# A change to a kernel

A Trainium2 kernel in raw Bass. Each change is traced through the code before it is run; then its result is given, and at the end why.

## The inputs

From the reference program:

~~~python
D_MODEL = 1024
BATCH = 1
SEQ = 256
DEPTH = 2
GRID_W = 64
CTX_LEN = 256
N_EVEN = (DEPTH + 1) // 2
N_ODD = DEPTH // 2
HEAD_DIM = 64
ATTN_HEADS = 8
KV_HEADS = 2
GQA_GROUP = ATTN_HEADS // KV_HEADS
WINDOW = 128
ATTN_BLOCK = 128
ROPE_BASE = 10000.0
GMLP_GROUPS = 8
GMLP_DIM = 64
CHUNK = 128
Q_W = ATTN_HEADS * HEAD_DIM
KV_W = KV_HEADS * HEAD_DIM
A_W = GMLP_GROUPS * GMLP_DIM
IN_W = Q_W + 2 * KV_W + 2 * A_W
MIX_W = Q_W + A_W
POOL_WINDOWS = (2, 4, 8, 16)
POOL_GROUPS = 4
POOL_DIM = D_MODEL // POOL_GROUPS
PEER_HEADS = 8
PEER_NKEYS = 128
PEER_EXPERTS = PEER_NKEYS * PEER_NKEYS
PEER_TOPK = 16
PEER_DKEY = 256
PEER_DHALF = PEER_DKEY // 2
PEER_BLOCK = 128
N_MOD = 6
EPS = 1e-6
DEPTH_2 = 1
NSA_HEADS = 8
NSA_KV_GROUPS = 2
NSA_HEADS_PER_GROUP = NSA_HEADS // NSA_KV_GROUPS
NSA_HEAD_DIM = 64
CMP_BLOCK = 32
CMP_STRIDE = 16
CMP_RATIO = CMP_BLOCK // CMP_STRIDE
CMP_HIDDEN = 256
SLC_BLOCK = 64
SLC_TOPK = 16
WINDOW_2 = 512
Q_BLOCK = 128
GLA_HEADS = 4
GLA_KEY_DIM = 64
def setup_inputs(seed=0):
    out = dict(first_inputs(seed))
    for name, value in second_inputs(seed + 1).items():
        if name != "x":
            out[name + "_2"] = value
    return out
def setup_inputs(seed=0):
    import zlib
    import numpy as np
    out = dict(_drawn_inputs(seed))
    spreads = {}
    factors = {'attn_sink': 8.0,
     'gmlp_b_s': 3.473,
     'pool_scale': 3.291,
     'cmp_pos_k_2': 64.0,
     'cmp_b1_k_2': 64.0,
     'cmp_b2_k_2': 64.0,
     'cmp_pos_v_2': 31.231,
     'cmp_b1_v_2': 28.04,
     'cmp_b2_v_2': 28.212,
     'gla_norm_g_2': 7.335,
     'b_grp_2': 28.96,
     'b_exp_2': 14.339,
     'g_final_2': 8.439,
     'cmp_w1_k_2': 3.696,
     'cmp_w2_k_2': 3.507,
     'g_ffn_2': 4.641}
    for name, (base, spread) in spreads.items():
        noise = np.random.default_rng([zlib.crc32(name.encode()), seed]).standard_normal(out[name].shape)
        drawn = base * np.exp(spread * noise) if base else spread * noise
        out[name] = __import__('jax').numpy.asarray(drawn.astype(out[name].dtype))
    for name, factor in factors.items():
        out[name] = (out[name] * factor).astype(out[name].dtype)
    return out
~~~

## The kernel

This version passes the check below. Parts that the changes do not touch are left out, as marked.

~~~python
from contextlib import ExitStack
import concourse.bass as bass
import numpy as np
from concourse import mybir
F32 = mybir.dt.float32
U32 = mybir.dt.uint32
I32 = mybir.dt.int32
ALU = mybir.AluOpType
ACT = mybir.ActivationFunctionType
AX = mybir.AxisListType.X
P = 128
T = 256
NT = T // P
D = 1024
KT = D // P
# ... lines 16 to 20 left out
PICKS = 128
# ... lines 22 to 37 left out
COL_AT, COL_W = offsets([
# ... lines 39 to 43 left out
NORMS = ["n1_0", "nctx", "n2_0", "n1_1", "n2_1", "nf1", "nmix", "nffn", "nf2"]
# ... lines 45 to 54 left out
DEALT = {"mod_w_0": CHUNKS_512, "mod_w_1": CHUNKS_512, "attn_in_w": INC, "attn_out_w": CHUNKS_512[0:2],
         "peer_w_q_0": CHUNKS_512[0:4], "peer_w_q_1": CHUNKS_512[0:4], "pool_w": [(0, 256)], "w_in_2": ZC,
         "cmp_w1_k_2": [(0, 256)], "cmp_w1_v_2": [(0, 256)], "w_proj_nsa_2": [(0, D)], "w_proj_gla_2": [(0, D)],
         "w_out_2": CHUNKS_512[0:2]}
Z_ORDER = (1, 0, 2, 3, 4, 5, 6, 7, 8, 9)
Z_TILES = [(1, 0), (0, 0), (1, 1), (0, 1)] + [(c, t) for c in Z_ORDER[2:] for t in range(NT)]
Z_BANK = (4, 5, 6, 7, 4, 5, 6, 7) + 8 * (6,) + (4, 5, 2, 3)
def z_tiles_to(c):
    return Z_TILES.index((c, NT - 1)) + 1
def rooted(tag, t):
    together = NORMS[0:2]
# ... lines 66 to 71 stand in the diff
    return 4 * TURNS.index(tag) + n
OPERANDS = {"tq1": 2, "pctx": 2, "tk1": 1, "ppool": 8, "tkc": 2, "th1": 1, "tq2": 4, "tgla": 3, "tkd": 2, "tgo": 2}
SHADOW = 4
STEPS = 15
ROWS = 18
LATE = (10, 11)
TOTALS = [{SHADOW + 1 + c: c for c in range(10)}, {SHADOW + 3: 10, SHADOW + 4: 11}]
QUERY = [(0, 0), (1, 0), (0, 1), (1, 1), (2, 0), (3, 0), (2, 1), (3, 1)]
QUARTERS = {1: [(2, 0), (2, 1)], 2: [(2, 2), (2, 3)]}
QUARTERS.update({3 + 13 * i // 10: [(3 + i // 4, i % 4)] for i in range(20)})
# ... lines 82 to 84 left out
PER = 2
GROUPS = PICKS * NT // PER
# ... lines 87 to 91 left out
def slot_free(l, n):
    return GROUPS * l + users(place_of(n), n)[-1] // PER + 1
def operand(tag, n):
    names = list(OPERANDS)
    return sum(OPERANDS[name] for name in names[:names.index(tag)]) + n
# ... lines 97 to 145 left out
def program(nc, a, out):
    ctx = ExitStack()
    with ctx:
# ... lines 149 to 154 left out
        S = Sems()
        const = sb("const", [P, CONST_W])
        cols = sb("cols", [P, COL_W])
        rows = sb("rows", [P, ROW_W])
        gvec = sb("gvec", [P, 2, D])
        ring = sb("ring", [P, RING, SLOT])
# ... lines 161 to 164 left out
        stat = sb("stat", [P, 64])
# ... lines 166 to 186 left out
        def col(name):
            at, n = COL_AT[name]
            return cols[:, at:at + n]
# ... lines 190 to 221 left out
        cwin = own[:, 0:504].rearrange("p (k n) -> p k n", k=KT)
# ... lines 223 to 228 left out
        idx_all = pe_(NT, PICKS).bitcast(U32)
        lone = [G_arena[:, 2 * i:2 * i + 2].rearrange("p a b -> p (a b)").rearrange("p (k n) -> p k n", k=KT) for i in range(2)]
        gate = pe_(NT, PICKS)
        act = pe_(NT, PICKS)
# ... lines 233 to 257 left out
        def dealt(name, c, k=KT):
            chunks = DEALT[name]
            at = k * sum(n for _, n in chunks[:c])
            return a[name][:, at:at + k * chunks[c][1]].rearrange("p (k n) -> p k n", k=k)
        loads, slots, freed, wat = [], [], [], {}
        turn = list(range(RING))
        def enter(load, used, k=None):
            turn.append(turn.pop(0 if k is None else turn.index(k)))
# ... lines 266 to 268 left out
        def stream(tag, aps, used, places=None):
            wat[tag] = len(loads)
            for c, ap in enumerate(aps):
                enter(ap, used(c), places and places[c])
        lent = {}
        def lend(l):
            lent[l] = turn[0:2]
            for _ in range(2):
                enter(None, ("up_used", GROUPS * (l + 1)))
            for k in lent[l]:
                turn.remove(k)
        def regain(l, at):
            turn[at:at] = lent[l]
        stream("mod0", [dealt("mod_w_0", c) for c in FIRST], lambda i: ("modp", i + 1))
        stream("in1", [dealt("attn_in_w", c) for c in range(4)],
               lambda c: (("pin1", 2), ("operands", operand("pctx", 2)), ("pin1", 6), ("pin1", 8))[c])
        def mod_row(r):
            return dealt("mod_w_0", 4 + r) if r < 8 else dealt("mod_w_1", r - 8)
        def query_used(l):
            return lambda c: ("pq", query_no(l, QUERY.index((c, 1))))
        stream("rows", [mod_row(r) for r in range(15)], lambda r: ("modp", 4 + r + 1), (0, 0, 1, 0, 1, 0, 2, 1, 0, 2, 1, 0, 3, 2, 1))
        stream("out1", [dealt("attn_out_w", c) for c in range(2)], lambda c: ("pout1", 3 + c), (0, 3))
        stream("wq0", [dealt("peer_w_q_0", 0)], query_used(0), (2,))
        stream("row_last", [mod_row(15)], lambda r: ("modp", 4 + 15 + 1), (1,))
        stream("wq0_more", [dealt("peer_w_q_0", c) for c in (1, 2)], lambda i: query_used(0)(i + 1), (1, 0))
# ... lines 294 to 300 stand in the diff
        stream("wq1_last", [dealt("peer_w_q_1", 3)], lambda c: query_used(1)(3))
        stream("in2", [dealt("w_in_2", c) for c in Z_ORDER[0:2]], lambda i: ("pin2", i + 3))
        regain(1, 0)
        stream("in2_third", [dealt("w_in_2", c) for c in Z_ORDER[2:3]], lambda i: ("pin2", 2 * i + 6))
        stream("w1k", [dealt("cmp_w1_k_2", 0, 16)], lambda c: ("hid", 1))
        stream("w1v", [dealt("cmp_w1_v_2", 0, 16)], lambda c: ("hid", 1))
        stream("in2_fill", [dealt("w_in_2", c) for c in Z_ORDER[3:8]], lambda i: ("pin2", 2 * i + 8))
        stream("nsa", [dealt("w_proj_nsa_2", 0, 4)], lambda c: ("branch", 4))
        stream("in2_last", [dealt("w_in_2", c) for c in Z_ORDER[8:10]], lambda i: ("pin2", 2 * i + 18))
        stream("gla", [dealt("w_proj_gla_2", 0, 4)], lambda c: ("branch", 8))
        stream("out2", [dealt("w_out_2", c) for c in range(2)], lambda c: ("pout2", c + 3), (2, 1))
        def query_load(l, c):
            if c == 3:
                return wat[f"wq{l}_last"]
            return wat["wq0_more"] + c - 1 if l == 0 and c else wat[f"wq{l}"] + c
        def row_load(r):
            return wat["rows"] + r if r < 15 else wat["row_last"]
        def z_load(c):
            i = Z_ORDER.index(c)
            for tag, first in (("in2_last", 8), ("in2_fill", 3), ("in2_third", 2), ("in2", 0)):
                if i >= first:
                    return wat[tag] + i - first
        def slot(i):
            _, k, n = loads[i].shape
# ... lines 325 to 333 left out
        def wait_gathered(eng, l, n):
            k = place_of(n)
            eng.wait_ge(S[f"gathered{k}"], 16 * (l * len(users(k, PICKS * NT)) + len(users(k, n)) + 1))
        g_landed = [S[f"g_landed{i}"] for i in range(2)]
        def wait_gain(eng, name):
            i = G_NAMES.index(name)
# ... lines 340 to 420 left out
        def _(sp):
            def load_mod_bias():
                for c in range(4):
                    sp.dma_start(modb[32 * c:32 * c + 1], a["mod_b"][0:1, 512 * c:512 * c + 512]).then_inc(S["in_modb"], 16)
            def load_gain(i):
                if i >= 2:
                    sp.wait_ge(S["gain_used"], i - 1)
                sp.dma_start(gvec[:, i % 2, :], a["gains"][i:i + 1, :].to_broadcast([P, D])).then_inc(g_landed[i % 2], 16)
            def load_weight(i):
                earlier = [j for j in range(i) if slots[j] == slots[i]]
                if earlier:
                    sem, value = freed[earlier[-1]]
                    sp.wait_ge(S[sem], value)
                sp.dma_start(slot(i), loads[i]).then_inc(w_landed[slots[i]], 16)
# ... lines 435 to 438 left out
            sp.dma_start(cols[:, 0:16], a["cols"][:, 0:16]).then_inc(S["in_c"], 16)
            sp.dma_start(const[:, 0:288], a["const"][:, 0:288]).then_inc(S["in_ident"], 16)
            sp.dma_start(x[:, :, :], a["x"].rearrange("(t p) d -> p t d", p=P)).then_inc(S["in_x"], 16)
# ... lines 442 to 446 left out
            sp.dma_start(ctxn, a["ctx"].rearrange("(t p) d -> p t d", p=P)).then_inc(S["in_ctx"], 16)
# ... lines 448 to 450 left out
            sp.dma_start(const[:, 288:band_at], a["const"][:, 288:band_at]).then_inc(S["in_const"], 16)
            sp.wait_ge(S["cB"], 1)
            sp.dma_start(mbias[0:8], a["mod_b"][0, 2048:6144].rearrange("(r n) -> r n", r=8)).then_inc(S["in_mbias"], 16)
            sp.dma_start(mbias[8:20], a["mod_b"][1, :].rearrange("(r n) -> r n", r=12)).then_inc(S["in_mbias"], 16)
            load_weight(wat["in1"] + 2)
            load_weight(wat["in1"] + 3)
            sp.dma_start(cols[:, 16:COL_W], a["cols"][:, 16:COL_W]).then_inc(S["in_cols"], 16)
            sp.dma_start(rows[:, 0:8], a["rows"][:, 0:8].to_broadcast([P, 8])).then_inc(S["in_rows"], 16)
            sp.dma_start(posi[:, :], a["pos3"]).then_inc(S["in_pos"], 16)
# ... lines 460 to 463 left out
            load_weights("row_last", 1)
            sp.wait_ge(S["turned"], turned("tcat", 4))
            for i in range(2):
                sp.dma_start(lone[i], mod_row(16 + i)).then_inc(S[f"lone_landed{i}"], 16)
            load_weights("wq0_more", 2)
            sp.wait_ge(S["rows_made"], 2)
            sp.dma_start(const[:, band_at:CONST_W], a["const"][:, band_at:CONST_W]).then_inc(S["in_const"], 16)
            load_weights("wq0_last", 1)
            sp.wait_ge(S["idx_ready"], 9)
# ... lines 473 to 481 stand in the diff
                load_weight(wat["wq1"] + c)
            load_weights("wq1_last", 1)
            sp.wait_ge(S["idx_ready"], 18)
            load_gain(5)
            load_gain(6)
            wait_gathered(sp, 1, PICKS * NT - 1)
            load_weights("in2", 2)
            load_weights("in2_third", 1)
            load_weights("w1k", 1)
            sp.dma_start(rows[:, 8:ROW_W], a["rows"][:, 8:ROW_W].to_broadcast([P, ROW_W - 8])).then_inc(S["in_rows"], 16)
            load_weights("w1v", 1)
            load_weights("in2_fill", 5)
            load_weights("nsa", 1)
            load_gain(7)
            load_weights("in2_last", 2)
            load_weights("gla", 1)
            load_weights("out2", 2)
            load_gain(8)
            def load_expert(i, j, k):
                w = ("w_gate_2", "w_up_2", "w_down_2")[j]
                sp.dma_start(w_moe[3 * k + j], a[w][2 * i + k]).then_inc(moe_landed[3 * k + j], 16)
            sp.wait_ge(S["branch"], 4)
            load_expert(0, 0, 1)
            sp.wait_ge(S["branch"], 8)
            load_expert(0, 0, 0)
            sp.wait_ge(S["zy"], 4)
            load_expert(0, 1, 1)
            load_expert(0, 2, 1)
            sp.wait_ge(S["pout2"], 4)
            load_expert(0, 1, 0)
            load_expert(0, 2, 0)
            for i in range(1, PAIRS):
                for j in range(3):
                    for k in range(2):
                        sp.wait_ge(S[("moe_g", "moe_u", "moe_y")[j]], 8 * i)
                        load_expert(i, j, k)
            for t in range(NT):
                sp.wait_ge(S["out_ready"], t + 1)
                sp.dma_start(out[P * t:P * t + P, :], h[:, t]).then_inc(S["stored"], 16)
            sp.wait_ge(S["stored"], 16 * NT)
        @block.gpsimd
        def _(pool):
            for l in range(2):
                for n in range(PICKS * NT):
                    t, at = n // PICKS, n % PICKS
                    if n == 0:
                        pool.wait_ge(S["idx_ready"], 9 * l + 1)
                    elif n == HEAD:
                        pool.wait_ge(S["idx_ready"], 9 * l + 2)
                    elif n % (2 * HEAD) == 0:
                        pool.wait_ge(S["idx_ready"], 9 * l + n // (2 * HEAD) + 2)
                    if users(place_of(n), n):
                        if n % PER == 0:
                            pool.wait_ge(S["up_used"], slot_free(l, n))
                    elif n == 4 and l == 0:
                        pool.wait_ge(S["pout1"], 4)
                    elif n == 2 * EARLY_SLOTS:
                        pool.wait_ge(S["pq"], query_no(l, QUERY.index((0, 1))))
                    elif n == 0:
                        pool.wait_ge(S["modp"], 4 + 18 + 2 * l)
                        if l:
                            pool.wait_ge(S["up_used"], GROUPS * l)
# ... lines 544 to 548 left out
        def _(act_):
            link = Chain(act_, S["act_chain"])
            def evac(tag, dsts, banks, before=0):
                for k, (dst, src) in enumerate(zip(dsts, banks)):
                    if tag in OPERANDS:
                        act_.wait_ge(S["operands"], operand(tag, k + 1))
                    else:
                        act_.wait_ge(S[tag], before + k + 1)
                    act_.activation(dst, src, ACT.Copy).then_inc(S["operands_ev" if tag in OPERANDS else tag + "_ev"], 1)
            def norm(tag, src, junk):
                for t in range(NT):
                    act_.activation(junk[:, t], src[:, t], ACT.Square, accum_out=stat[:, t:t + 1]).then_inc(S["norm_sum"], 1)
                norm_root(tag)
            def norm_root(tag):
                act_.wait_ge(S["norm_mean"], rooted(tag, 0))
                act_.activation(stat[:, 4:6], stat[:, 2:4], ACT.Sqrt).then_inc(S["norm_root"], 1)
            def tile_sum(src, junk, t):
                act_.activation(junk[:, t], src[:, t], ACT.Square, accum_out=stat[:, t:t + 1]).then_inc(S["norm_sum"], 1)
            def tile_root(tag, t):
                act_.wait_ge(S["norm_mean"], rooted(tag, t))
                act_.activation(stat[:, 4 + t:5 + t], stat[:, 2 + t:3 + t], ACT.Sqrt).then_inc(S["norm_root"], 1)
            def root_table():
                act_.activation(stat[:, 12:13], ones[:, 0:1], ACT.Sqrt)
            def tile_turned_out(tag, t, dst=hT):
                for half in range(2):
                    g = 2 * t + half
                    act_.wait_ge(S["turned"], turned(tag, g + 1))
                    act_.activation(dst[:, 4 * half:4 * half + 4, P * t:P * t + P],
                                    bank[g][:, :].rearrange("p (k t) -> p k t", k=4), ACT.Copy).then_inc(S["turned_ev"], 1)
            def transposes_out(tag, dst=hT):
                for t in range(NT):
                    tile_turned_out(tag, t, dst)
# ... lines 581 to 584 left out
            act_.activation(cols[:, 0:16], cols[:, 0:16], ACT.Silu).then_inc(S["silu_c"], 1)
# ... lines 586 to 597 left out
            def x_half_out(half):
                for t in range(NT):
                    act_.wait_ge(S["turned"], turned("t1_0", NT * half + t + 1))
                    act_.activation(hT[:, 4 * half:4 * half + 4, P * t:P * t + P],
                                    bank[4 + 2 * t + half][:, :].rearrange("p (k t) -> p k t", k=4), ACT.Copy).then_inc(
# ... lines 603 to 610 left out
            for t in range(NT):
                act_.activation(h[:, t], x[:, t], ACT.Square, accum_out=stat[:, t:t + 1]).then_inc(S["norm_sum"], 1)
            act_.wait_ge(S["norm_mean"], 1)
            act_.activation(stat[:, 4:6], stat[:, 2:4], ACT.Sqrt).then_inc(S["norm_root"], 1)
# ... lines 615 to 664 left out
            def peer(l):
# ... lines 666 to 690 left out
                def gate_out(m, head=1):
                    t, c = m // 4, m % 4
                    part = gate[:, t, 32 * c:32 * c + 32] if m else gate[:, 0, 16 * head:16 * head + 16]
                    act_.wait_ge(S["gate_in"], selections(l, m, head))
                    act_.activation(part, part, ACT.Exp).then_inc(S["gate_exp"], 1)
# ... lines 696 to 706 left out
                if l == 0:
                    tile_root("n2_0", 1)
                query_out(1)
                def weigh(j):
                    t, at = PER * j // PICKS, PER * j % PICKS
                    part = act[:, t, at:at + PER]
                    act_.wait_ge(S["down_used"], GROUPS * l + j + 1)
                    link(act_.activation(part, part, ACT.Gelu_apprx_tanh))
                    if j in (0, 8) or j % HEAD == 0:
                        act_.wait_ge(S["gates"], selections(l, j // HEAD, j // 8))
                    for k in range(at, at + PER):
                        ins = act_.activation(act[:, t, k:k + 1], act[:, t, k:k + 1], ACT.Copy, scale=gate[:, t, k:k + 1])
                    link(ins)
                    if j >= 2:
                        act_.wait_ge(S["up_used"], GROUPS * l + j - 1)
                    for k in range(PER):
                        ins = act_.activation(diag[:, PER * (j % 2) + k], ident, ACT.Copy, scale=act[:, t, at + k:at + k + 1])
                    ins.then_inc(S["diag_made"], 1)
                for j in range(GROUPS):
# ... lines 726 to 742 left out
                    first = ("n1_1", "nf1")[l]
# ... lines 744 to 748 left out
                    if l and (g, i) == (14, 2):
                        act_.wait_ge(S["normed"], normed("nf1", 1))
# ... lines 751 to 759 left out
            tile_root("n1_1", 1)
            for k in range(8):
                act_.wait_ge(S["operands"], operand("ppool", 2 * (k // 2) + 2))
# ... lines 763 to 768 left out
            act_.wait_ge(S["normed"], normed("nf1", 2))
# ... lines 770 to 793 left out
            act_.wait_ge(S["operands"], operand("tq2", 4))
# ... lines 795 to 853 left out
            act_.activation(gt2, gt2, ACT.Exp, scale=-1.0).then_inc(S["gla_a"], 1)
# ... lines 855 to 890 left out
            with act_.If(crowded == 0):
                def tokens(n):
                    for half in range(2):
                        act_.wait_ge(S["x_sel"], n + 1)
                        act_.activation(xs[:, 4 * half:4 * half + 4].rearrange("p a b -> p (a b)"), bank[half][:, :],
# ... lines 896 to 918 left out
            for t in range(NT):
                act_.wait_ge(S["x_moe"], t + 1)
                tile_sum(x, h, t)
                tile_root("nf2", t)
        @block.vector
        def _(v):
            link = Chain(v, S["dve_chain"])
            def bc(ap, axis, n):
                ap = ap.unsqueeze(axis)
# ... lines 928 to 933 stand in the diff
                v.wait_ge(S["norm_root"], rooted(tag, 0))
                link(v.reciprocal(stat[:, 6:8], stat[:, 4:6]))
                for t in range(NT):
                    ins = v.scalar_tensor_tensor(out=dst[:, t], in0=src[:, t], scalar=stat[:, 6 + t:7 + t], in1=scale,
                                                 op0=ALU.mult, op1=ALU.mult)
                    if shift is not None:
                        link(ins)
                        ins = v.tensor_tensor(dst[:, t], dst[:, t], shift, ALU.add)
                    ins.then_inc(S["normed"], 1)
            def tile_mean(tag, t):
                v.wait_ge(S["norm_sum"], normed(tag, t + 1))
                v.tensor_scalar(stat[:, 2 + t:3 + t], stat[:, t:t + 1], 1.0 / D, EPS, ALU.mult, ALU.add).then_inc(S["norm_mean"], 1)
# ... lines 946 to 954 stand in the diff
                v.scalar_tensor_tensor(out=dst[:, t], in0=x[:, t], scalar=stat[:, 6 + t:7 + t], in1=scale,
                                       op0=ALU.mult, op1=ALU.mult).then_inc(S["normed"], 1)
            def add_tile(t, banks, gain, tag, done):
                for c in range(2):
                    v.wait_ge(S[tag], 2 * t + c + 1)
                    part = x[:, t, 512 * c:512 * c + 512]
                    link(v.tensor_tensor(gt[:, c], bank[banks[c]][:, :], gain[:, 512 * c:512 * c + 512], ALU.mult))
                    ins = v.tensor_tensor(part, part, gt[:, c], ALU.add)
                    if c:
# ... lines 964 to 966 left out
            def gain_into(scale, name):
                g = wait_gain(v, name)
                return v.scalar_tensor_tensor(out=scale, in0=scale, scalar=1.0, in1=g, op0=ALU.add, op1=ALU.mult)
            def top16(step, values, indices, scores, rows):
                for r in rows:
                    if step == 0:
                        ins = v.max(values(r)[:, 0:8], scores(r))
                    elif step == 1:
                        ins = v.max_index(indices(r)[:, 0:8], values(r)[:, 0:8], scores(r))
                    elif step == 2:
                        ins = v.match_replace(scores(r), values(r)[:, 0:8], scores(r), NEG)
                    elif step == 3:
# ... lines 979 to 982 left out
            def add_product(dst, products, gain, tag, done):
                for k in range(4):
                    c, t = k // 2, k % 2
                    v.wait_ge(S[tag], k + 1)
                    part = dst[:, t, 512 * c:512 * c + 512]
                    if gain is None:
                        ins = v.tensor_tensor(part, part, products[k][:, :], ALU.add)
                    else:
                        link(v.tensor_tensor(gt[:, k % 2], products[k][:, :], gain[:, 512 * c:512 * c + 512], ALU.mult))
                        ins = v.tensor_tensor(part, part, gt[:, k % 2], ALU.add)
                    if c == 1:
                        ins.then_inc(S[done], 1)
                    else:
                        link(ins)
            link(v.memset(cwin, 0.0))
            link(v.memset(both, 0.0))
            v.memset(mbias, 0.0).then_inc(S["cB"], 1)
            v.wait_ge(S["silu_c"], 1)
# ... lines 1001 to 1008 stand in the diff
            link(v.reciprocal(stat[:, 6:8], stat[:, 4:6]))
            g1 = wait_gain(v, "norm1_0")
            for half in range(2):
                v.wait_ge(S["mod_ev"], 2 * half + 2)
                scale = by_half(mod[:, 1], half)
                link(v.scalar_tensor_tensor(out=scale, in0=scale, scalar=1.0, in1=by_half(g1, half), op0=ALU.add, op1=ALU.mult))
                for t in range(NT):
                    part = by_half(h[:, t], half)
                    link(v.scalar_tensor_tensor(out=part, in0=by_half(x[:, t], half), scalar=stat[:, 6 + t:7 + t], in1=scale,
                                                op0=ALU.mult, op1=ALU.mult))
                    v.tensor_tensor(part, part, by_half(mod[:, 0], half), ALU.add).then_inc(S["normed" if half else "x1_half"], 1)
            rope = cst("rope").rearrange("p (t f) -> p t f", t=NT)
            def rope1(t, n, c0):
                src = proj[:, t, c0:c0 + 128 * n].rearrange("p (j a f) -> p j a f", j=2, a=n)
                dst = qk[:, t, c0:c0 + 128 * n].rearrange("p (a j f) -> p j a f", a=n, j=2)
                tmp = tmp1[:, 0:64 * n].rearrange("p (j a f) -> p j a f", j=2, a=n)
                for axis in range(2):
                    x1, x2 = (src[:, :, :, 32 * axis + 16 * i:32 * axis + 16 * i + 16] for i in range(2))
                    o1, o2 = (dst[:, :, :, 32 * axis + 16 * i:32 * axis + 16 * i + 16] for i in range(2))
# ... lines 1028 to 1040 left out
            v.wait_ge(S["norm_sum"], normed("nctx", NT))
            v.tensor_scalar(stat[:, 2:4], stat[:, 0:2], 1.0 / D, EPS, ALU.mult, ALU.add).then_inc(S["norm_mean"], 1)
            v.wait_ge(S["norm_root"], rooted("nctx", 0))
            link(v.reciprocal(stat[:, 6:8], stat[:, 4:6]))
# ... lines 1045 to 1049 left out
            for t in range(NT):
                link(v.scalar_tensor_tensor(out=ctxn[:, t], in0=ctxn[:, t], scalar=stat[:, 6 + t:7 + t], in1=modc[:, 1],
                                            op0=ALU.mult, op1=ALU.mult))
                v.tensor_tensor(ctxn[:, t], ctxn[:, t], modc[:, 0], ALU.add).then_inc(S["normed"], 1)
            v.wait_ge(S["normed"], normed("nctx", NT))
            v.tensor_copy(stat[:, 8:9], stat[:, 6:7]).then_inc(S["gain_used"], 1)
# ... lines 1056 to 1137 left out
            out1(3)
            gmlp_out()
            v.wait_ge(S["attn_o"], 4)
            v.wait_ge(S["mod_ev"], 16)
            gain_into(mod[:, 4], "norm2_0").then_inc(S["gain_used"], 1)
            v.wait_ge(S["gain_used"], 2)
            def peer(l):
                def start(t):
                    v.wait_ge(S["x_mix"], NT * l + t + 1)
                    tile_mean(f"n2_{l}", t)
# ... lines 1148 to 1153 stand in the diff
                    add_tile(1, (2, 3), mod[:, 2], "py_pool", "x_mix")
                    start(1)
                def top_k(m, step, h0=0, h1=2):
                    t, c = m // 4, m % 4
                    sides, picks = range(2 * h0, 2 * h1), slice(16 * h0, 16 * h1)
                    heads = h1 - h0
                    if step == 0:
                        v.wait_ge(S["ps_ev"], query_no(l, QUERY.index((c, t))) if h1 == 2 else 9 * l + 1)
                    if step < 5:
                        top16(step, lambda r: v16[:, r // 2, r % 2], lambda r: i16[:, r], lambda r: s16[t][:, 4 * c + r], sides)
                    elif step == 5:
# ... lines 1165 to 1168 left out
                    elif step < 11:
                        top16(step - 6, lambda r: bv[:, r], lambda r: bp[:, r], lambda r: cand[:, r], range(h0, h1))
                    elif step == 11:
# ... lines 1172 to 1181 left out
                    elif step < 14:
# ... lines 1183 to 1201 left out
                def down(g):
                    t, hh = g // 8, g % 8
                    for k in range(HEAD):
# ... lines 1205 to 1212 left out
                        if l == 0 and (g, k) == (0, 0):
                            tile_mean("n2_0", 1)
# ... lines 1215 to 1227 left out
                        elif g < BLOCKS - 2 and n % 4 < 3 and n - n // 4 < STEPS:
                            top_k(g // 2 + 1, n - n // 4)
                        if g < BLOCKS - 2 and n == 24:
                            gates(g // 2 + 1)
                def add_experts(t):
                    v.wait_ge(S["up_used"], GROUPS * l + GROUPS // NT * (t + 1))
                    v.wait_ge(S["pq_ev"], query_no(l, 7))
                    if l:
                        v.wait_ge(S["mod_ev"], 16 + 12)
# ... lines 1237 to 1245 stand in the diff
                if l:
                    v.tensor_tensor(mrows2, mrows1, bank[7][:, :], ALU.add).then_inc(S["rows_made"], 1)
                else:
                    v.tensor_tensor(mrows1, bank[7][:, :], mbias, ALU.add).then_inc(S["rows_made"], 1)
                    add_tile(1, (2, 3), mod[:, 2], "pout1", "x_mix")
                for g in range(BLOCKS):
                    down(g)
                    if g == 9:
                        add_experts(0)
                    if l == 0 and g == 12:
                        tile_mean("n1_1", 0)
# ... lines 1257 to 1262 left out
                    if l == 0 and g == 14:
# ... lines 1264 to 1268 left out
                        tile_norm("n1_1", 0, x, h, mod[:, 1], mod[:, 0])
# ... lines 1270 to 1279 left out
            tile_mean("n1_1", 1)
            tile_norm("n1_1", 1, x, h, mod[:, 1], mod[:, 0])
# ... lines 1282 to 1286 left out
            v.wait_ge(S["normed"], normed("nmix", NT))
            v.tensor_copy(stat[:, 8:9], stat[:, 6:7]).then_inc(S["gain_used"], 2)
            posf = stat[:, 12:15]
# ... lines 1290 to 1303 left out
            for part in parts:
                link(v.scalar_tensor_tensor(out=ang, in0=turns, scalar=-float(part), in1=ang, op0=ALU.mult, op1=ALU.add))
# ... lines 1306 to 1309 left out
            def rope2(dst, src, tmp, n, row):
                np_ = src.shape[0]
                j = 2 if src.shape[1] > 64 else 1
                src = src.rearrange("p (j a f) -> p j a f", j=j, a=n)
                dst = dst.rearrange("p (a j f) -> p j a f", j=j, a=n)
                u = tmp.rearrange("p (j a f) -> p j a f", j=j, a=n)
                cos, sin = (bc(bc(trig[0:np_, row, i, :], 1, n), 1, j) for i in range(2))
                link(v.tensor_tensor(u, src[:, :, :, 32:64], sin, ALU.mult))
                link(v.tensor_tensor(dst[:, :, :, 0:32], src[:, :, :, 0:32], cos, ALU.mult))
                link(v.tensor_tensor(dst[:, :, :, 0:32], dst[:, :, :, 0:32], u, ALU.subtract))
                link(v.tensor_tensor(u, src[:, :, :, 32:64], cos, ALU.mult))
                link(v.tensor_tensor(dst[:, :, :, 32:64], src[:, :, :, 0:32], sin, ALU.mult))
                return v.tensor_tensor(dst[:, :, :, 32:64], dst[:, :, :, 32:64], u, ALU.add)
# ... lines 1323 to 1327 left out
            v.wait_ge(S["operands_ev"], operand("tkc", 2))
            X5 = X.rearrange("p v k (g n) -> p v k g n", g=2)
            for kv in range(2):
                pos = col("posk" if kv == 0 else "posv")
                for g in range(2):
                    raw = kdT[:, 2 * kv + g].rearrange("p (n m b) -> p m n b", m=8, b=2)
                    for b in range(2):
                        q = slice(64 * b, 64 * b + 64)
                        for half in range(2):
                            ins = v.tensor_tensor(X5[q, kv, 8 * half:8 * half + 8, g, 0:15], raw[q, :, half:half + 15, b],
                                                  bc(pos[q, 8 * half:8 * half + 8], 2, 15), ALU.add)
# ... lines 1339 to 1368 left out
            v.wait_ge(S["operands_ev"], operand("tq2", 4))
# ... lines 1370 to 1431 left out
            def gated_a(k):
                c, t = k // 2, k % 2
                v.wait_ge(S["branch"], k + 1)
                v.tensor_tensor(zx[:, t, 512 * c:512 * c + 512], bank[4 + k][:, :],
                                z[:, t, Z_MA + 512 * c:Z_MA + 512 * c + 512], ALU.mult).then_inc(S["ya"], 1)
            v.wait_ge(S["operands_ev"], operand("tgla", 3))
# ... lines 1438 to 1526 left out
            for t in range(NT):
                for c in range(2):
                    v.wait_ge(S["branch"], 4 + 2 * t + c + 1)
# ... lines 1530 to 1533 left out
            def add_out2(t, c):
                v.wait_ge(S["pout2"], 2 * t + c + 1)
                part = x[:, t, 512 * c:512 * c + 512]
                return v.tensor_tensor(part, part, bank[4 + 2 * c + t][:, :], ALU.add)
# ... lines 1538 to 1585 left out
            v.wait_ge(S["normed"], normed("nffn", NT))
            v.tensor_copy(stat[:, 8:9], stat[:, 6:7]).then_inc(S["gain_used"], 1)
            router(1)
            def dense_moe():
                v.tensor_copy(stat[:, 8:9], stat[:, 6:7]).then_inc(S["hdn_made"], 2)
                v.tensor_copy(stat[:, 9:10], stat[:, 6:7]).then_inc(S["moe_added"], 4)
                with v.Fori(0, 16) as e:
                    for k in range(2):
# ... lines 1594 to 1597 left out
                        for i in range(4):
                            t, c = i // 2, i % 2
                            v.wait_ge(S["moe_y"], e * 8 + (4 * k + i + 1))
                            part = x[:, t, 512 * c:512 * c + 512]
                            v.scalar_tensor_tensor(out=part, in0=bank[4 + i][:, :], scalar=cmb[:, t].rearrange("p (a b) -> p b a", b=2)[:, k, bass.ds(e, 1)], in1=part,
# ... lines 1603 to 1625 left out
            with v.If(crowded == 0):
# ... lines 1627 to 1643 left out
                for t in range(NT):
                    v.wait_ge(S["combined"], PAIRS + t)
                    for c in range(2):
                        part = x[:, t, 512 * c:512 * c + 512]
                        ins = v.tensor_tensor(part, part, bank[4 + 2 * t + c][:, :], ALU.add)
# ... lines 1649 to 1651 left out
            with v.Else():
                dense_moe()
                v.tensor_copy(stat[:, 8:9], stat[:, 12:13]).then_inc(S["x_moe"], NT)
            g = wait_gain(v, "final_2")
            for t in range(NT):
                tile_mean("nf2", t)
                v.wait_ge(S["norm_root"], rooted("nf2", t))
                link(v.reciprocal(stat[:, 6 + t:7 + t], stat[:, 4 + t:5 + t]))
                v.scalar_tensor_tensor(out=h[:, t], in0=x[:, t], scalar=stat[:, 6 + t:7 + t], in1=g, op0=ALU.mult,
                                       op1=ALU.mult).then_inc(S["out_ready"], 1)
        @block.tensor
        def _(pe):
# ... lines 1664 to 1668 left out
            def accumulate(dst, pairs):
                for i, (lhsT, rhs) in enumerate(pairs):
                    ins = pe.matmul(dst, lhsT, rhs, start=i == 0, stop=i == len(pairs) - 1)
# ... lines 1672 to 1677 left out
            def tile_transposes(src, t):
                for half in range(2):
                    for q in range(4):
                        ins = pe.transpose(tile(bank[2 * t + half], q), tile(src[:, t], 4 * half + q), ident)
                    ins.then_inc(S["turned"], 1)
            def transposes(tag, src, ready, per=1):
                for t in range(NT):
                    if ready in NORMS:
                        pe.wait_ge(S["normed"], normed(ready, t + 1))
                    else:
                        pe.wait_ge(S[ready], per * (t + 1))
                    tile_transposes(src, t)
# ... lines 1690 to 1695 left out
            def quartered(dst, column, w):
                for k in range(2):
                    for j in range(4):
                        ins = pe.matmul(dst[32 * j:32 * j + 32, :], column(2 * j + k), w[:, 2 * j + k],
                                        start=k == 0, stop=k == 1, skip_group_check=True)
                return ins
            def lone_row(l, i, r, first, last):
                pe.wait_ge(S[f"lone_landed{i}"], 16 * (l + 1))
                for k in range(2):
                    for j in range(4):
                        ins = pe.matmul(bank[7][32 * j:32 * j + 32, :], cwin[:, 2 * j + k, 31 - r:63 - r], lone[i][:, 2 * j + k],
# ... lines 1707 to 1737 left out
            def x_half(half):
                for t in range(NT):
                    pe.wait_ge(S["normed" if half else "x1_half"], t + 1)
                    for q in range(4):
                        ins = pe.transpose(tile(bank[4 + 2 * t + half], q), tile(h[:, t], 4 * half + q), ident)
                    ins.then_inc(S["turned"], 1)
            def in_tiles(*tiles):
                for k in tiles:
# ... lines 1746 to 1750 left out
                    elif k == 4:
                        pe.wait_ge(S["a_s_ev"], 4)
                    elif k > 4:
# ... lines 1754 to 1756 left out
            def row_parts(*rows):
                for r in rows:
# ... lines 1759 to 1762 left out
                    for k in range(2):
                        for j in range(4):
                            ins = pe.matmul(bank[7][32 * j:32 * j + 32, :], cwin[:, 2 * j + k, 31 - r:63 - r], slot(i)[:, 2 * j + k],
# ... lines 1766 to 1768 left out
            pe.wait_ge(S["cB"], 3)
# ... lines 1770 to 1785 left out
            pe.wait_ge(S["cB"], 4)
# ... lines 1787 to 1792 left out
            for t in range(NT):
                for p in range(4):
                    ins = pe.transpose(tile(bank[5 + t], p), tile(qk[:, t], p), ident)
                ins.then_inc(S["operands"], 1)
            pe.wait_ge(S["turned_ev"], turned("tctx", 4))
            for t in range(NT):
                accumulate(bank[t][:, 0:256], [(tile(hcT[:, i], t), slot(wat["in1"] + 1)[:, i, 0:256]) for i in range(KT)]).then_inc(
                    S["operands"], 1)
            row_parts(1)
            pe.wait_ge(S["rope1"], 4)
            pe.wait_ge(S["operands_ev"], operand("pctx", NT))
# ... lines 1804 to 1806 left out
            ins.then_inc(S["operands"], 1)
# ... lines 1808 to 1843 left out
            pe.wait_ge(S["operands_ev"], operand("tk1", 1))
# ... lines 1845 to 1848 left out
            for it in range(4):
# ... lines 1850 to 1863 left out
                elif it == 1:
# ... lines 1865 to 1868 left out
                elif it == 2:
# ... lines 1870 to 1876 left out
            pe.wait_ge(S["pin1_ev"], 8)
            for r in range(8):
                if r >= 4:
                    pe.wait_ge(S["mod_ev"], 8 + r - 3)
                pe.matmul(bank[r % 4][:, :], rows_of(r), mrows, start=True, stop=True).then_inc(S["mod"], 1)
            pe.wait_ge(S["mod_ev"], 16)
            pe.wait_ge(S["mixed"], NT)
            transposes("tcat", mixcat, "attn_o", per=2)
            pe.wait_ge(S["attn_o"], 4)
            project_out1(0, 0)
# ... lines 1887 to 1894 stand in the diff
                        ins.then_inc(S["operands"], 1)
# ... lines 1896 to 1903 stand in the diff
                        ins.then_inc(S["turned"], 1)
                def quarter(s, k):
                    c, t = QUERY[s]
                    i = query_load(l, c)
                    if k == 0:
                        if t == 0:
                            wait_weight(pe, i)
                        else:
                            pe.wait_ge(S["turned_ev"], turned(tag, 4))
                        pe.wait_ge(S["pq_ev"], query_no(l, max(s - 2, 0)))
# ... lines 1914 to 1946 left out
                else:
                    pe.wait_ge(S["cB"], 5)
# ... lines 1949 to 1955 left out
                for j in range(GROUPS):
# ... lines 1957 to 1962 left out
                    pe.wait_ge(S["diag_made"], GROUPS * l + j + 1)
                    for k in range(PER):
                        row = gslot(l, PER * j + k)[:, D:2 * D]
                        for c in range(2):
                            ins = pe.matmul(bank[2 * t + c][:, :], diag[:, PER * (j % 2) + k], row[:, 512 * c:512 * c + 512],
                                            start=j % (GROUPS // NT) == 0 and k == 0,
                                            stop=(j + 1) % (GROUPS // NT) == 0 and k == PER - 1, skip_group_check=True)
                    ins.then_inc(S["up_used"], 1)
# ... lines 1971 to 1974 left out
                    for part in QUARTERS.get(j, ()):
                        quarter(*part)
# ... lines 1977 to 1981 left out
                    if l and (g, i) == (BLOCKS - 1, 6):
                        pe.wait_ge(S["normed"], normed("nmix", 1))
# ... lines 1984 to 1989 left out
            for t in range(NT):
                for c in range(2):
                    pe.wait_ge(S["operands_ev"], operand("ppool", 4 * c + 4))
# ... lines 1993 to 2011 left out
            pe.wait_ge(S["normed"], normed("nmix", 2))
# ... lines 2013 to 2015 left out
            for kv in range(2):
# ... lines 2017 to 2020 left out
                ins.then_inc(S["operands"], 1)
# ... lines 2022 to 2034 left out
            ins.then_inc(S["operands"], 1)
            pe.wait_ge(S["pin2_ev"], 6)
            for t in range(NT):
# ... lines 2038 to 2040 left out
                ins.then_inc(S["operands"], 1)
            pe.wait_ge(S["operands_ev"], operand("th1", 1))
# ... lines 2043 to 2048 left out
            ins.then_inc(S["operands"], 1)
            z_tiles(7)
            pe.wait_ge(S["cmp_v"], 2)
            pe.transpose(bank[3][:, 0:64], kc2[0:64, 0:128], ident[0:64, 0:64]).then_inc(S["operands"], 1)
# ... lines 2053 to 2061 left out
            pe.wait_ge(S["operands_ev"], operand("tq2", 4))
# ... lines 2063 to 2122 left out
            def gla_operands():
                pe.wait_ge(S["pin2_ev"], z_tiles_to(4))
                for n, (c0, width) in enumerate(((Z_GQ, 128), (Z_GK, 128), (Z_GA, 16))):
# ... lines 2126 to 2129 left out
                    ins.then_inc(S["operands"], 1)
            def gla_logits():
                pe.wait_ge(S["operands_ev"], operand("tgla", 3))
# ... lines 2133 to 2135 left out
            def project4(weight, ready, k):
                i = wat[weight]
                if k == 0:
                    wait_weight(pe, i)
                    if ready == "tgo":
                        pe.wait_ge(S["operands_ev"], operand(ready, NT))
                    else:
                        pe.wait_ge(S[ready], NT)
                c, t = k // 2, k % 2
                accumulate(bank[4 + k][:, :], [(tile(zT[:, q], t), slot(i)[:, q, 512 * c:512 * c + 512]) for q in range(4)]
                           ).then_inc(S["branch"], 1)
# ... lines 2147 to 2156 left out
            for q in range(2):
                for t in range(NT):
                    ins = pe.transpose(tile(bank[q], t), tile(gt2[:, q], t), ident)
                ins.then_inc(S["operands"], 1)
            for t in range(NT):
                for q in range(2):
                    for g in range(2):
                        half = slice(64 * g, 64 * g + 64)
                        ins = pe.matmul(tile(bank[2 + g], 2 * t + q), tile(gkT[half, q], t), tile(gqT[half, q], t),
# ... lines 2166 to 2168 left out
            for i, n in enumerate(HALVES):
                if i == 2:
                    pe.wait_ge(S["operands_ev"], operand("tkd", 2))
# ... lines 2172 to 2175 left out
                for t in range(NT):
                    for q in range(2):
                        for g in range(2):
                            half = slice(64 * g, 64 * g + 64)
                            later = tile(pair[half, q], t).rearrange("p (j w s) -> p j w s", w=2, s=n)[:, :, 1]
                            at = 64 * (2 * t + q)
                            ins = pe.matmul(level_out(i, g)[:, at:at + 64], tile(pair[half, q], t), later,
                                            start=True, stop=True)
                ins.then_inc(S["lev_dot"], 1)
            pe.wait_ge(S["operands_ev"], operand("tkd", 2))
# ... lines 2186 to 2209 left out
            for t in range(NT):
                for k in range(4):
                    ins = pe.transpose(tile(bank[t], k), tile(zcat[:, t], k), ident)
                ins.then_inc(S["operands"], 1)
# ... lines 2214 to 2216 left out
            def out2(t, c, *parts):
                pe.wait_ge(S["turned_ev"], turned("tzy", 2 * t + 2))
                w = slot(wat["out2"] + c)
                wait_weight(pe, wat["out2"] + c)
# ... lines 2221 to 2223 left out
                if KT - 1 in parts:
                    ins.then_inc(S["pout2"], 1)
            def turn_ffn(t):
                pe.wait_ge(S["normed"], normed("nffn", t + 1))
# ... lines 2228 to 2235 left out
            out2(0, 0, *range(KT))
            turn_zy(1)
            out2(0, 1, *range(KT))
            out2(1, 0, *range(5))
            turn_ffn(0)
            out2(1, 0, *range(5, KT))
            route(0)
            out2(1, 1, *range(KT))
# ... lines 2244 to 2337 left out
def kernel(**inputs):
# ... lines 2339 to 2350 left out
    part = {
# ... lines 2352 to 2357 left out
    cols = np.concatenate([part[n] for n in COL_AT], 1)
# ... lines 2359 to 2375 left out
    whole = {"w_proj_nsa_2": by_pair_of_heads(f["w_proj_nsa_2"][0]), "mod_w_0": f["mod_w"][0], "mod_w_1": f["mod_w"][1], "peer_w_q_0": f["peer_w_q"][0], "peer_w_q_1": f["peer_w_q"][1],
             "pool_w": f["pool_w"][0].reshape(D, 256)}
    arrays = {
        "x": f["x"][0], "ctx": f["ctx"][0], "const": shape_constants(), "cols": np.ascontiguousarray(cols), "rows": rows,
# ... lines 2380 to 2390 left out
~~~

## The check

Each version is built for the chip and then run in the instruction-level simulator with its race detector on. The run must end, and the outputs must be finite and agree with the reference within bounds. A version can fail by a data race, a semaphore race, a deadlock, NaN or inf, wrong values, a read of memory that it has not written, or a refusal by the build. The simulator fills memory that was never written with NaN and refuses most reads of bytes that still belong to an earlier tile.

## Change 1, to the kernel above

~~~diff
--- before.py
+++ after.py
@@ -66,6 +66,9 @@
     return together.index(tag) + 1 if tag in together else NORM_ORDER.index((tag, t)) - 1
 def query_no(l, s):
     return 9 * l + s + 2
+SHIFTED = [(name, t) for name in ("n2_0", "n1_1", "n2_1") for t in range(NT)]
+def half_normed(tag, n):
+    return SHIFTED.index((tag, n - 1)) + 1
 def normed(tag, n):
     return NORM_ORDER.index((tag, n - 1)) + 1
 def turned(tag, n):
@@ -294,7 +297,7 @@
         turn[:] = [3, 2, 1, 0]
         lend(0)
         stream("wq0_last", [dealt("peer_w_q_0", 3)], lambda c: query_used(0)(3))
-        regain(0, 0)
+        regain(0, 2)
         stream("pool", [dealt("pool_w", 0)], lambda c: ("py_pool", 4))
         stream("wq1", [dealt("peer_w_q_1", c) for c in range(3)], query_used(1))
         lend(1)
@@ -473,9 +476,10 @@
             load_gain(2)
             load_gain(3)
             load_gain(4)
-            sp.wait_ge(S["up_used"], GROUPS)
+            wait_gathered(sp, 0, PICKS * NT - 1)
             load_weights("pool", 1)
             load_weights("wq1", 1)
+            sp.wait_ge(S["up_used"], GROUPS)
             for i in range(2):
                 sp.dma_start(lone[i], mod_row(8 + LATE[i])).then_inc(S[f"lone_landed{i}"], 16)
             for c in (1, 2):
@@ -928,6 +932,8 @@
                 shape = list(ap.shape)
                 shape[axis] = n
                 return ap.to_broadcast(shape)
+            def by_half(ap, half):
+                return ap[:, 512 * half:512 * half + 512]
             def norm(tag, src, dst, scale, shift=None):
                 v.wait_ge(S["norm_sum"], normed(tag, NT))
                 v.tensor_scalar(stat[:, 2:4], stat[:, 0:2], 1.0 / D, EPS, ALU.mult, ALU.add).then_inc(S["norm_mean"], 1)
@@ -946,9 +952,12 @@
             def tile_norm(tag, t, src, dst, scale, shift):
                 v.wait_ge(S["norm_root"], rooted(tag, t))
                 link(v.reciprocal(stat[:, 6 + t:7 + t], stat[:, 4 + t:5 + t]))
-                link(v.scalar_tensor_tensor(out=dst[:, t], in0=src[:, t], scalar=stat[:, 6 + t:7 + t], in1=scale,
-                                            op0=ALU.mult, op1=ALU.mult))
-                v.tensor_tensor(dst[:, t], dst[:, t], shift, ALU.add).then_inc(S["normed"], 1)
+                for half in range(2):
+                    part = by_half(dst[:, t], half)
+                    link(v.scalar_tensor_tensor(out=part, in0=by_half(src[:, t], half), scalar=stat[:, 6 + t:7 + t],
+                                                in1=by_half(scale, half), op0=ALU.mult, op1=ALU.mult))
+                    v.tensor_tensor(part, part, by_half(shift, half), ALU.add).then_inc(
+                        S["normed" if half else "half_normed"], 1)
             def tile_gained(tag, t, dst, scale):
                 v.wait_ge(S["norm_root"], rooted(tag, t))
                 link(v.reciprocal(stat[:, 6 + t:7 + t], stat[:, 4 + t:5 + t]))
@@ -1001,8 +1010,6 @@
             for k in range(2):
                 v.tensor_copy(both[:, :, k:k + 1], cols[:, 8 * k:8 * k + 8].rearrange("p (a b) -> p a b", b=1)).then_inc(S["cB"], 1)
             v.tensor_copy(cwin[:, :, 31:32], cols[:, 0:8].rearrange("p (a b) -> p a b", b=1)).then_inc(S["cB"], 1)
-            def by_half(ap, half):
-                return ap[:, 512 * half:512 * half + 512]
             v.wait_ge(S["norm_sum"], NT)
             v.tensor_scalar(stat[:, 2:4], stat[:, 0:2], 1.0 / D, EPS, ALU.mult, ALU.add).then_inc(S["norm_mean"], 1)
             v.wait_ge(S["norm_root"], 1)
@@ -1148,6 +1155,10 @@
                     shifted(t)
                 def shifted(t):
                     tile_norm(f"n2_{l}", t, x, h, mod[:, 4], mod[:, 3])
+                if l:
+                    v.wait_ge(S["operands"], operand("ppool", 8))
+                    link(v.memset(cwin, 0.0))
+                    v.tensor_copy(cwin[:, :, 31:32], cols[:, 0:8].rearrange("p (a b) -> p a b", b=1)).then_inc(S["cB"], 1)
                 add_tile(0, (4, 5) if l == 0 else (0, 1), mod[:, 2], ("pout1", "py_pool")[l], "x_mix")
                 start(0)
                 if l:
@@ -1237,9 +1248,6 @@
                     for c in range(2):
                         link(v.tensor_tensor(gx[:, c], bank[2 * t + c][:, :], mod[:, 5, 512 * c:512 * c + 512], ALU.mult))
                     v.tensor_tensor(x[:, t], x[:, t], flat(gx), ALU.add).then_inc(S["x_peer"], 1)
-                if l:
-                    link(v.memset(cwin, 0.0))
-                    v.tensor_copy(cwin[:, :, 31:32], cols[:, 0:8].rearrange("p (a b) -> p a b", b=1)).then_inc(S["cB"], 1)
                 for step in range(STEPS):
                     top_k(0, step, 0, 1)
                 v.wait_ge(S["modp"], 4 + 18 + 2 * l)
@@ -1887,8 +1895,11 @@
             project_out1(0, 1)
             project_out1(1, 0)
             def pool_bands(t):
-                pe.wait_ge(S["normed"], normed("n1_1", t + 1))
                 for k in range(8):
+                    if k == 0:
+                        pe.wait_ge(S["half_normed"], half_normed("n1_1", t + 1))
+                    elif k == 4:
+                        pe.wait_ge(S["normed"], normed("n1_1", t + 1))
                     ins = pe.matmul(bank[4 + k // 2][:, 256 * (k % 2):256 * (k % 2) + 256], tile(h[:, t], k), band[:, t, k // 2],
                                     start=t == 0 and k % 2 == 0, stop=t == NT - 1, skip_group_check=True)
                     if t == NT - 1:
@@ -1896,8 +1907,11 @@
             def peer(l):
                 tag, ready = f"t2_{l}", f"n2_{l}"
                 def turn(t):
-                    pe.wait_ge(S["normed"], normed(ready, t + 1))
                     for half in range(2):
+                        if half == 0:
+                            pe.wait_ge(S["half_normed"], half_normed(ready, t + 1))
+                        else:
+                            pe.wait_ge(S["normed"], normed(ready, t + 1))
                         g = 2 * t + half
                         for q in range(4):
                             ins = pe.transpose(tile(bank[g], q), tile(h[:, t], 4 * half + q), ident)
~~~

### Trace

1. Hunks in order.
- `SHIFTED` and `half_normed(tag, n)`: a new count for a new semaphore, values 1 to 6.
- `regain(0, 2)`: alters `turn`, and so the ring slot of every later load placed by turn.
- SP: `wait_gathered(sp, 0, 255)` replaces the `up_used` wait before `pool` and the first `wq1` load; `up_used` moves after them.
- `by_half` moves up in the vector block.
- `tile_norm` works in halves of 512 columns and increments `half_normed`, then `normed`.
- The `cwin` rebuild for l = 1 moves ahead of `add_tile(0, ...)`, behind `operands` >= `operand("ppool", 8)`.
- `pool_bands` and `turn` on PE wait for each half.

2. Do the `half_normed` numbers match? `SHIFTED` is (n2_0,0),(n2_0,1),(n1_1,0),(n1_1,1),(n2_1,0),(n2_1,1). The printed `tile_norm` calls run on the vector queue as `shifted(0)`, `shifted(1)` of layer 0, n1_1 tiles 0 and 1, then layer 1's two. They give 1 to 6. `normed` still rises once per tile. One engine makes all the increments, so the counts close.

3. Is a half read too early? In `pool_bands`, k = 0..3 reads columns 0 to 511 of `h[:, t]`, which the half-0 add wrote before its increment; k = 4 waits for `normed`. In `turn`, half 0 reads 4*0+q, also columns 0 to 511. Inside a half the multiply is linked before the in-place add. The second half writes columns 512 to 1023, disjoint from what PE reads meanwhile. Apart from the [128, 1] scalar, every operand is an SBUF slice of [128, 512], legal on the vector engine.

4. Are the transpose banks free one half earlier? In layer 1, `turn(0)` overwrites banks 0 and 1, which `add_tile(0, (0, 1), ...)` reads before `start(0)`; `turn(1)` overwrites 2 and 3, read before `start(1)`. The products from those banks are linked ahead of the adds that use them, and the normalisation follows through `x_mix` and the sums. No bank is released early by a printed line.

5. `by_half` is now defined before `tile_norm`; later uses in the same block still see it.

6. `cwin` move: `cB` still gets mbias 1, `both` 2 and 3, the first `cwin` 4, the second 5, so PE's `cB` >= 5 for layer 1 is met. The new wait is for the pool band matmuls, which PE issues without needing layer 1's `cwin`, so no cycle appears. `cwin` lies in `own[:, 0:504]`; what else uses those bytes between the new and old places is left out. This stays open.

7. Slots by hand. After `turn[:] = [3, 2, 1, 0]`, `lend(0)` takes [3, 2] and leaves [1, 0]. `wq0_last` goes to slot 1, leaving [0, 1].
- Before: `regain(0, 0)` gives [3, 2, 0, 1]; pool 3, wq1 2, 0, 1; `lend(1)` takes [3, 2].
- After: `regain(0, 2)` gives [0, 1, 3, 2]; pool 0, wq1 1, 3, 2; `lend(1)` takes [0, 1].

8. Are the earlier loads safe? Pool in slot 0 waits for `wq0_more`'s second chunk, `pq` of (2,1). wq1 chunk 0 in slot 1 waits for `wq0_last`, `pq` of (3,1). Chunks 1 and 2 go to lent slots 3 and 2, whose last entry is `("up_used", GROUPS)`, 128. Moving the explicit wait thus exposes no lent slot, and `lone` still follows it.

9. Layer 1's lent pair is again the pool slot and the wq1 chunk 0 slot, in that order. Gather n = 2 * `EARLY_SLOTS` waits for `pq` of (0,1), which fits slot 1; the pool slot is finished before layer 1's indices exist. `gslot` takes l, but its body is left out. It is consistent if it follows `lent[l]`.

10. Later slots. After `lend(1)`, `turn` is [3, 2].
- After: wq1_last 3; in2 2, 3; `regain(1, 0)` gives [0, 1, 2, 3]; third 0; w1k 1; w1v 2; fill 3, 0, 1, 2, 3; nsa 0; in2_last 1, 2; gla 3; out2 fixed at 2, 1.
- Before: wq1_last 0; in2 1, 0; [3, 2, 1, 0]; third 3; w1k 2; w1v 1; fill 0, 3, 2, 1, 0; nsa 3; in2_last 2, 1; gla 0; out2 2, 1.
So nsa and gla have exchanged slots 3 and 0, while out2 keeps its fixed places.

11. Do the weight waits still hold? nsa in slot 0 waits `pin2` 10; gla in slot 3 waits 16; out2's first chunk in slot 2 waits 20, its second in slot 1 waits 18. `load_weight` takes these from `freed`, and none depends on the load itself. No deadlock here.

12. Does anything assume the old slots? The unchanged expert loads: after `branch` >= 4, `load_expert(0, 0, 1)` writes `w_moe[3]`; after `branch` >= 8, `load_expert(0, 0, 0)` writes `w_moe[0]`; after `pout2` >= 4, `w_moe[1]` and `w_moe[2]`; after `zy` 4, `w_moe[4]` and `w_moe[5]`. Those release points are exactly nsa's old slot 3 (freed at `branch` 4), gla's old slot 0 (`branch` 8), and out2's slots 1 and 2 (`pout2` 4). The index of `w_moe` equals the ring slot in all four cases, which points to an overlay by fixed slot. The definition of `w_moe` is left out, so this is an inference.

13. Follow it. At `branch` = 4 the nsa products are done, from slot 0. SP then writes `w_moe[3]`, slot 3 under that overlay, which now holds gla. `project4` with gla reads `slot(wat["gla"])` for `branch` 5 to 8, later. SP has issued the gla load earlier on the same queue, but the DMA page of the Trainium skill says two DMAs are not ordered by their queue, and no wait stands between expert write and PE read. `branch` >= 8 would have been needed for slot 3. The result is an unordered DMA write against PE reads, and against the gla load.

14. Weighing. The halves, their counts, the SP waits and slot reuse in the ring close on printed lines. Two things remain: the unseen neighbours of `own`, and the expert overlay. The overlay is the stronger: if `w_moe[3]` is ring slot 3, the access is unordered on every schedule, and the race detector would report it before any value is compared. If `w_moe` is instead built from the slots of nsa and gla by name, the version passes. The forecast is a data race on the gla weights.

Verdict before the run: it fails with a data race (chance of passing: 40 in 100).

### Result

The version failed with a data race.

~~~text
RaceCondition: Single-core race (core 0)
WRITE(ring) without proper synchronization with prior op WRITE(ring) that updates w_landed3 to 160, but this WRITE only waited on w_landed3 >= 144. Both are SDMA packets (numbered per (queue, engine) ring, over the whole run, in the order their producers registered them): prior is packets on HWDGE queue of SP (qSPDynamicHW) engines 0,1,2,3,4,5,6,7,8,9,10,11,12,13,14,15 (#76 on engine 0); current is packets on HWDGE queue of SP (qSPDynamicHW) engines 0,1,2,3,4,5,6,7,8,9,10,11,12,13,14,15 (#80 on engine 0): same ring (engine 0), but no packet from #76 up to (not including) #80 carries DMB or WB, [cut]
Prior Instruction I-187 :  SP DMACopy wait:S[pin2]>=16 out=[dt.float32@ring_set+12288:[[16384, 128], [1, 4096]]] in=[dt.float32@in_w_proj_gla_2_set:[[4096, 128], [1, 4096]]] queue=qSPDynamicHW mode=Copy oob_is_err=True cce_op=AluOpType.bypass single_packet=False ant_dge_precooked=True  update:S[w_landed3]+=16
Current Instruction I-195 :  SP DMACopy wait:S[branch]>=4 out=[dt.float32@ring_set+12288:[[16384, 128], [1, 4096]]] in=[dt.float32@in_w_gate_2_set+524288:[[4096, 128], [1, 4096]]] queue=qSPDynamicHW mode=Copy oob_is_err=True cce_op=AluOpType.bypass single_packet=False ant_dge_precooked=True  update:S[w_landed3]+=16
~~~

## Trying a fix

Step 13 found this: I-187 loads gla into ring+12288, slot 3, taking w_landed3 to 160, and I-195, load_expert(0, 0, 1), writes there after branch >= 4 alone. A repair swaps the two expert loads, so slot 0 follows nsa and slot 3 follows gla. The message is cut.

~~~diff
--- before.py
+++ after.py
@@ -506,7 +506,7 @@
                 sp.dma_start(w_moe[3 * k + j], a[w][2 * i + k]).then_inc(moe_landed[3 * k + j], 16)
             sp.wait_ge(S["branch"], 4)
+            load_expert(0, 0, 0)
+            sp.wait_ge(S["branch"], 8)
             load_expert(0, 0, 1)
-            sp.wait_ge(S["branch"], 8)
-            load_expert(0, 0, 0)
             sp.wait_ge(S["zy"], 4)
             load_expert(0, 1, 1)
~~~

At branch 4 nsa has been read from slot 0; at branch 8 gla has landed and been read from slot 3. Slots 2 and 1 still wait for pout2 4. The chief risk is a left-out expert wait count: the move gives slots 0 and 3 new load totals, and a literal count would now be wrong. Counts taken from slots are likelier. The unseen neighbours of cwin are a smaller risk, so a pass is expected. Chance of passing: 82 in 100.

The patched version passed the check.

The patched version, not run on a chip, passes. The patch cures the fault: slot 3 is written only after gla has been read, and no wait is added. It gives up no part of the change; the two gate loads only trade order. The pass also bears out that the left-out expert counts admit the new slot totals, a guess of the forecast. Those totals come from `regain(0, 2)` and not from the swap of the two loads, and by the lists of step 10 slots 1 and 2 have new ones as well. That `w_moe[0]` to `w_moe[2]` lie on slots 0 to 2 stays inferred. No other printed place needs mending.

## Why change 1 failed

The deciding rule is on the DMA page of the Trainium skill: sharing a queue does not order a DMA's write after an earlier DMA's write. The later DMA must be issued behind a wait that is met only once the earlier one has completed. Before the change nsa held slot 3, so the first expert release covered both its landing and its reads.

A chip would be harmed: the expert data can mix with or replace gla's weights before `project4` reads them, and the extra increments on the shared semaphore can satisfy a wait too early.

The trace in hindsight. The forecast was right. Steps 10, 12 and 13 decided it, and they hold.

Step 12 rested on a guess, since the definition of `w_moe` is left out. The message settles it for `w_moe[3]`; the other three places stay inferred. Of step 13's two conflicts the message names the one with the gla load; the one with the PE reads follows from the code. Its remark that slot 3 needs `branch` >= 8 agrees with the patched version's pass.

Step 2 rested partly on the unprinted call that normalises layer 0's second tile, step 6 on the left-out users of `own`, and step 9 on `gslot`. The patched version keeps those lines, and its run reported no fault there.

To carry over. When a change reorders a round robin of buffer slots, list the new slot of every later load and compare it with each access that names a slot by fixed number. Check that the wait before that access is met only after the load now in that slot has landed and has been read.
